# A change to a kernel

A Trainium2 kernel in raw Bass. Each change is traced through the code before it is run; then its result is given, and at the end why.

## The inputs

From the reference program:

~~~python
D_MODEL = 1024
BATCH = 1
SEQ = 512
DEPTH = 2
ATTN_HEADS = 8
HEAD_DIM = 64
ATTN_WIDTH = ATTN_HEADS * HEAD_DIM
DILATED_PATTERNS = ((128, 1), (512, 4), (2048, 16))
REL_BUCKETS = 32
REL_MAX_DISTANCE = 1024
SSD_HEADS = 16
SSD_HEADDIM = 64
SSD_INNER = SSD_HEADS * SSD_HEADDIM
SSD_GROUPS = 2
SSD_STATE = 128
SSD_XBC = SSD_INNER + 2 * SSD_GROUPS * SSD_STATE
SSD_CONV = 7
SSD_CHUNK = 128
SC_WIDTH = 512
SC_CONV = 3
MIX_WIDTH = ATTN_WIDTH + SSD_INNER + SC_WIDTH
N_IN = 3 * ATTN_WIDTH + SSD_INNER + SSD_XBC + 2 * SSD_HEADS + 3 * SC_WIDTH
D_FF = 2816
FFN_CONV = 3
EPS = 1e-6
NEG_INF = -1e30
kernel_name = "hybrid_dilated_ssd_shortconv_encoder"
_drawn_inputs = setup_inputs
def setup_inputs(seed: int = 0) -> dict:
    key = jax.random.key(seed)
    ks = jax.random.split(key, 24)
    nrm = lambda k, shape: jax.random.normal(k, shape, jnp.float32)
    dt0 = jnp.exp(jax.random.uniform(ks[8], (DEPTH, 2, SSD_HEADS), jnp.float32,
                                     math.log(1e-3), math.log(1e-1)))
    return {
        "x": nrm(ks[0], (BATCH, SEQ, D_MODEL)),
        "rel_table": 0.5 * nrm(ks[1], (REL_BUCKETS, ATTN_HEADS)),
        "norm1_g": 1.0 + 0.1 * nrm(ks[2], (DEPTH, D_MODEL)),
        "w_in": nrm(ks[3], (DEPTH, D_MODEL, N_IN)) * D_MODEL ** -0.5,
        "q_norm_g": 1.0 + 0.1 * nrm(ks[4], (DEPTH, HEAD_DIM)),
        "k_norm_g": 1.0 + 0.1 * nrm(ks[5], (DEPTH, HEAD_DIM)),
        "ssd_conv_w": nrm(ks[6], (DEPTH, SSD_CONV, SSD_XBC)) * SSD_CONV ** -0.5,
        "ssd_conv_b": 0.01 * nrm(ks[7], (DEPTH, SSD_XBC)),
        "ssd_dt_bias": dt0 + jnp.log(-jnp.expm1(-dt0)),
        "ssd_a_log": jnp.log(jax.random.uniform(ks[9], (DEPTH, 2, SSD_HEADS), jnp.float32, 1.0, 16.0)),
        "ssd_d": 1.0 + 0.1 * nrm(ks[10], (DEPTH, SSD_HEADS)),
        "ssd_norm_g": 1.0 + 0.1 * nrm(ks[11], (DEPTH, SSD_INNER)),
        "sc_conv_w": nrm(ks[12], (DEPTH, SC_CONV, SC_WIDTH)) * SC_CONV ** -0.5,
        "sc_conv_b": 0.01 * nrm(ks[13], (DEPTH, SC_WIDTH)),
        "w_out": nrm(ks[14], (DEPTH, MIX_WIDTH, D_MODEL)) * MIX_WIDTH ** -0.5,
        "norm2_g": 1.0 + 0.1 * nrm(ks[15], (DEPTH, D_MODEL)),
        "ffn_w_up": nrm(ks[16], (DEPTH, D_MODEL, 2 * D_FF)) * D_MODEL ** -0.5,
        "ffn_conv_w": nrm(ks[17], (DEPTH, FFN_CONV, 2 * D_FF)) * FFN_CONV ** -0.5,
        "ffn_conv_b": 0.01 * nrm(ks[18], (DEPTH, 2 * D_FF)),
        "ffn_w_down": nrm(ks[19], (DEPTH, D_FF, D_MODEL)) * D_FF ** -0.5,
    }
def setup_inputs(seed=0):
    import zlib
    import numpy as np
    out = dict(_drawn_inputs(seed))
    spreads = {}
    factors = {'q_norm_g': 6.744,
     'k_norm_g': 5.996,
     'ssd_conv_b': 3.958,
     'sc_conv_b': 8.0,
     'ffn_conv_b': 6.478}
    for name, (base, spread) in spreads.items():
        noise = np.random.default_rng([zlib.crc32(name.encode()), seed]).standard_normal(out[name].shape)
        drawn = base * np.exp(spread * noise) if base else spread * noise
        out[name] = __import__('jax').numpy.asarray(drawn.astype(out[name].dtype))
    for name, factor in factors.items():
        out[name] = (out[name] * factor).astype(out[name].dtype)
    return out
~~~

## The kernel

This version passes the check below. Parts that the changes do not touch are left out, as marked.

~~~python
import math
from contextlib import ExitStack
import numpy as np
import concourse.bass as bass
from concourse import mybir
F32, F32R = mybir.dt.float32, mybir.dt.float32r
ACT, ALU = mybir.ActivationFunctionType, mybir.AluOpType
P = 128
D_MODEL, SEQ, DEPTH = 1024, 512, 2
HEADS, HEAD_DIM = 8, 64
PATTERNS = ((128, 1), (512, 4), (2048, 16))
BUCKETS, MAX_DISTANCE = 32, 1024
SSD_HEADS, SSD_GROUPS = 16, 2
SSD_TAPS, D_FF = 7, 2816
EPS, NEG = 1e-6, -1e30
ATTN_W, SSD_W, SC_W = 512, 1024, 512
KT = D_MODEL // P
QT = SEQ // P
CHUNK = KT * P
FF_T = D_FF // P
DOWN_C = -(-FF_T // KT)
DIR = 32
# ... lines 23 to 25 left out
C_DT, C_OUT = 44, 46
# ... lines 27 to 39 left out
PA_N1, PA_N2, PA_QG, PA_KG = _cols(KT), _cols(KT), _cols(1), _cols(1)
PA_CONV7, PA_D, PA_SNG = _cols(12 * 8), _cols(8), _cols(8)
PA_SC, PA_FF = _cols(4 * 4), _cols(2 * FF_T * 4)
PA_DTB, PA_ALOG = _cols(64), _cols(64)
PA_N = _at
# ... lines 45 to 50 stand in the diff
    def __call__(self, ins):
        ins.then_inc(self.sem, 1)
        self.n += 1
        self.eng.wait_ge(self.sem, self.value())
    def value(self):
        return self.n if self.turn is None else self.turn[0] * self.turn[1] + self.n
# ... lines 57 to 62 left out
def build_trunk(nc, a):
# ... lines 64 to 66 left out
    def sem(name):
        return ctx.enter_context(nc.semaphore(name))
# ... lines 69 to 79 left out
    X = sb("x_stream", [P, KT, SEQ])
    CON = sb("constants", [P, len(CONSTS), P])
    con = {n: CON[:, i, :] for i, n in enumerate(CONSTS)}
# ... lines 83 to 87 left out
    WLO = sb("w_lo", [P, 2, CHUNK], F32R)
    T = sb("t_normed", [P, 2, SEQ])
    SQ = sb("squares", [P, 2, SEQ])
    RSTD = sb("rstd", [P, SEQ])
    DT = sb("dt", [P, QT, 64])
    DA = sb("dt_a", [P, QT, 64])
    SM = sb("small", [P, 4, QT * 64])
    EW = sb("decays", [P, QT, P])
    WS = sb("state_weights", [P, QT, 64])
    AS = sb("cumsum_columns", [P, QT, 64])
# ... lines 98 to 108 left out
    PTS, BIAS = o1["probs_t"], o1["bias_t"]
    XT, BT, CSHI, CSLO, EA = (o1[n] for n in ("x_tok", "b_tok", "cs_hi", "cs_lo", "exp_cs"))
    o2 = overlay(
        "region_m",
        [("ff_hi", [P, FF_T, SEQ], F32R), ("ff_lo", [P, FF_T, SEQ], F32R), ("ff_gate", [P, 2, SEQ], F32),
         ("ff_val", [P, 2, SEQ], F32), ("ff_silu", [P, SEQ], F32), ("ff_prod", [P, SEQ], F32)],
        [("mh_ssd", [P, 8, SEQ], F32R), ("ml_ssd", [P, 8, SEQ], F32R), ("mh_at", [P, 4, SEQ], F32R),
         ("ml_at", [P, 4, SEQ], F32R), ("mh_sc", [P, 4, SEQ], F32R), ("ml_sc", [P, 4, SEQ], F32R)],
        [("z", [P, 8, SEQ], F32), ("xc", [P, 8, SEQ], F32), ("q", [P, 4, SEQ], F32), ("k", [P, 4, SEQ], F32),
         ("qk_sq", [P, 8, SEQ], F32), ("bc", [P, 4, SEQ], F32), ("v", [P, QT, ATTN_W], F32),
# ... lines 119 to 125 stand in the diff
    )
# ... lines 127 to 137 stand in the diff
    scratch = nc.dram_tensor("bias_rows", [HEADS, P, REL], F32).ap()
    layer_go = sem("layer_go")
    x_stored = sem("x_stored")
    con_landed, x_landed, setup_landed = sem("con_landed"), sem("x_landed"), sem("setup_landed")
    idr_done, eps_done = sem("idr_done"), sem("eps_done")
    bias_mm, bias_row, bias_stored = sem("bias_mm"), sem("bias_row"), sem("bias_stored")
    first_cleared = layer_end = sem("layer_end")
    par_landed = sem("par_landed")
    w_landed = [sem("w_landed0"), sem("w_landed1")]
    w_hi, w_lo = sem("w_hi"), sem("w_lo")
    w_used = sem("w_used")
    evac = [sem("evac0"), sem("evac1")]
    dve_step = sem("dve_step")
    sq_done, ss_done, ln_done, root_done = sem("sq_done"), sem("ss_done"), sem("ln_done"), sem("root_done")
    t_done = sem("t_done")
    n_hi, n_lo = sem("n_hi"), sem("n_lo")
    x_added = sem("x_added")
    tap_first, silu_done = sem("tap_first"), sem("silu_done")
    qk_sq, qk_ss, qk_ln, qk_root, qk_norm = (sem(n) for n in ("qk_sq", "qk_ss", "qk_ln", "qk_root", "qk_norm"))
    v_copied = sem("v_copied")
    cx_tap, sc_hi, sc_lo = sem("cx_tap"), sem("sc_hi_done"), sem("sc_lo_done")
# ... lines 159 to 171 stand in the diff
        return PAR[:, col:col + n] if isinstance(col, int) else PAR[:, bass.ds(col, n)]
    def tile_of(tensor, t):
        if isinstance(t, int):
            return tensor[:, t, :]
        return tensor[:, bass.ds(t, 1), :].rearrange("p a s -> p (a s)")
    def column(d, h):
        return d * DIR + h
    def direction_chunk(j):
        d, i = j % 2, j // 2
        return d, (i if d == 0 else QT - 1 - i)
    def rms_hi(name, k):
        if name in ("norm1", "norm2"):
# ... lines 184 to 190 stand in the diff
        sp.dma_start(CON[:, :, :], a["constants"]).then_inc(con_landed, 16)
        sp.dma_start(X[:, :, :], a["x_t"].rearrange("(k p) s -> p k s", p=P)).then_inc(x_landed, 16)
        sp.dma_start(o2["onehot"][:, :], a["onehot"]).then_inc(setup_landed, 16)
        sp.dma_start(o2["log_count"][:, :], a["log_count"]).then_inc(setup_landed, 16)
        sp.dma_start(o2["table"][:, :], a["rel_table"]).then_inc(setup_landed, 16)
        sp.wait_ge(bias_row, 2)
        sp.dma_start(scratch, o2["bias_row"][:, :].unsqueeze(1).to_broadcast([HEADS, P, REL])).then_inc(bias_stored, 16)
        def load(src, row, b, chunk, n=CHUNK, first=False):
            if not first:
                sp.wait_ge(w_lo, chunk - 1)
# ... lines 201 to 242 left out
    def _(pool):
        g = nc.gpsimd
        def w_low(b, done):
            pool.wait_ge(w_hi, done)
            g.tensor_tensor(WLO[:, b, :], W[:, b, :], WHI[:, b, :].bitcast(F32), ALU.subtract).then_inc(w_lo, 1)
        def low_next(first, count):
            with pool.Fori(0, count // 2) as i:
                for b in range(2):
                    w_low(b, i * 2 + (first + b + 3))
        def rms_low(name, dst):
            for k in range(RMS_TILES[name]):
                at = RMS_BASE[name] + k
                pool.wait_ge(n_hi, at + 1)
                g.tensor_tensor(dst(k), T[:, at % 2, :], rms_hi(name, k).bitcast(F32), ALU.subtract).then_inc(n_lo, 1)
        with pool.Fori(0, DEPTH) as layer:
# ... lines 258 to 260 left out
            pool.sem_inc(ff_lo, 1)
# ... lines 262 to 265 left out
            with pool.Fori(0, 2) as i:
                for j in range(6):
                    w_low(j % 2, i * 6 + (C_SC + j + 3))
                    if j % 3 == 2:
                        t = i * 2 + j // 3
                        pool.wait_ge(sc_hi, t + 2)
                        g.tensor_tensor(tile_of(o2["ml_sc"], t), SCP[:, :], tile_of(o2["mh_sc"], t).bitcast(F32),
                                        ALU.subtract).then_inc(sc_lo, 1)
# ... lines 274 to 279 stand in the diff
                    n, col = grp * 6 + j, column(d, 8 * grp)
                    pool.wait_ge(ws_done, 1)
                    pool.wait_ge(tok_copied, 8)
                    if n >= 2:
                        pool.wait_ge(st_mm, n - 1)
                    g.tensor_tensor(XS[:, j % 2, :].rearrange("p (h e) -> p h e", e=64),
# ... lines 286 to 303 stand in the diff
                    w_low(j % 2, i * 4 + (C_UP + j + 3))
                    if j % 2 == 1:
                        t = i * 2 + j // 2
                        pool.wait_ge(ff_hi, t + 2)
                        g.tensor_tensor(tile_of(FLO, t), FP[:, :], tile_of(FHI, t).bitcast(F32), ALU.subtract)\
                            .then_inc(ff_lo, 1)
            low_next(C_DOWN, DOWN_C * KT - 2)
            pool.drain().then_inc(layer_end, 1)
    @block.scalar
    def _(act):
        sc = nc.scalar
        def w_high(b, landed):
            act.wait_ge(w_landed[b], landed)
            sc.activation(WHI[:, b, :], W[:, b, :], ACT.Copy).then_inc(w_hi, 1)
# ... lines 318 to 337 stand in the diff
        act.wait_ge(eps_done, 2)
        act.wait_ge(x_landed, 16)
        with act.Fori(0, DEPTH) as layer:
            act.wait_ge(layer_go, layer + 1)
# ... lines 342 to 348 stand in the diff
                    act.wait_ge(silu_done, acc_read)
                col = tile * 8 + PA_CONV7
                sc.activation(ACC7[:, b, :], bank(b), ACT.Identity, bias=par(col + 7), scale=par(col + 3)).then_inc(tap_first, 1)
            def silu(b, dst, done):
                act.wait_ge(evac[b], done)
                sc.activation(dst, ACC7[:, b, :], ACT.Silu).then_inc(silu_done, 1)
# ... lines 355 to 389 left out
            with act.Fori(0, 2) as i:
                for j in range(6):
                    t = i * 2 + j // 3
                    high_next(C_SC + j, i, 6)
                    if j % 3 == 0:
                        act.wait_ge(evac[j % 2], i * 3 + (N_SC + j - 2) // 2 + 1)
                        sc.activation(SCC[:, :], bank(j % 2), ACT.Copy).then_inc(evac[j % 2], 1)
                    if j % 3 == 1:
                        act.wait_ge(evac[j % 2], i * 3 + ((N_SC + j) // 2 + 1))
                        act.wait_ge(sc_hi, t + 1)
                        sc.activation(SCA[:, :], CX[:, :], ACT.Identity, bias=par(t * 4 + (PA_SC + 3)),
                                      scale=par(t * 4 + (PA_SC + 1))).then_inc(cx_tap, 1)
            for b in range(2):
                high_next(C_DT + b)
            act.wait_ge(dt_x, 1)
            sc.activation(SM[:, 1, :], SM[:, 1, :], ACT.Exp).then_inc(dt_e, 1)
# ... lines 406 to 411 stand in the diff
                if h >= 2:
                    act.wait_ge(at_pv, h - 1)
                sc.activation(PTS[:, h % 2, :, qt * P:qt * P + P], bank(4 + u % 2).rearrange("p (j i) -> p j i", i=P),
                              ACT.Copy).then_inc(at_ptc, 1)
            def at_out(t):
                act.wait_ge(at_pv, 2 * t + 2)
                sc.activation(o2["mh_at"][:, t, :], bank(6 + t % 2), ACT.Copy).then_inc(at_hi, 1)
# ... lines 419 to 429 left out
            at_out(HEADS // 2 - 1)
            act.wait_ge(cs_mm, 1)
            sc.activation(T[0:64, 0, :], BANK[0:64, 2, :], ACT.Copy).then_inc(cs_row, 1)
# ... lines 433 to 440 stand in the diff
                    dst, src = XT[:, n // 2, (n % 2) * 512:(n % 2) * 512 + 512], bank(5 + n % 2)
# ... lines 442 to 464 stand in the diff
                    high_next(C_UP + j, i, 4)
                    sc.activation((FG, FV)[j % 2][:, pb, :], bank(j % 2), ACT.Identity, bias=par(col + 3), scale=par(col + 1))\
                        .then_inc(ff_tap, 1)
                    if j % 2 == 1:
                        act.wait_ge(evac[0], t + (N_UP // 2 + 1))
                        act.wait_ge(ff_hi, t + 1)
                        sc.activation(FS[:, :], FG[:, pb, :], ACT.Silu).then_inc(ff_silu, 1)
# ... lines 472 to 476 left out
    def _(dve):
# ... lines 478 to 487 left out
        with dve.Fori(0, DEPTH) as layer:
# ... lines 489 to 493 left out
            step = Steps(dve, dve_step)
            def rms(name, src, gain):
                base = RMS_BASE[name]
                dve.wait_ge(root_done, list(RMS_BASE).index(name) + 1)
                for k in range(RMS_TILES[name]):
                    if base + k >= 2:
                        dve.wait_ge(n_lo, base + k - 1)
                    v.scalar_tensor_tensor(T[:, k % 2, :], src(k), par(gain + k), RSTD[:, :], ALU.mult, ALU.mult)\
                        .then_inc(t_done, 1)
            def taps(acc, src, col, offsets, last=None):
                for m, (tap, o) in enumerate(offsets):
                    lo, hi = max(0, -o), SEQ - max(0, o)
                    ins = v.scalar_tensor_tensor(acc[:, lo:hi], src[:, lo + o:hi + o], par(col + tap), acc[:, lo:hi],
# ... lines 507 to 519 left out
            for n in range(8):
                dve.wait_ge(evac[n % 2], (N_QK + n) // 2 + 1)
                src = tile_of((Q, K)[n // 4], n % 4)
                v.tensor_tensor(QKSQ[:, n, :], src, src, ALU.mult).then_inc(qk_sq, 1)
            for n in range(8):
                dve.wait_ge(qk_root, 1)
                src = tile_of((Q, K)[n // 4], n % 4)
# ... lines 527 to 545 left out
            dve.wait_ge(w_used, C_OUT)
            for c in range(QT):
                step(v.tensor_tensor(SM[:, 0, 64 * c:64 * c + 64], BANK[:, 2 + c, 0:64], par(PA_DTB, 64), ALU.add))
            dtf = DT[:, :, :].rearrange("p c n -> p (c n)")
# ... lines 550 to 552 left out
            v.tensor_tensor(SM[:, 1, :], SM[:, 1, :], dtf, ALU.subtract).then_inc(dt_x, 1)
            dve.wait_ge(dt_e, 1)
            v.tensor_scalar(SM[:, 2, :], SM[:, 1, :], 1.0, None, ALU.add).then_inc(dt_w, 1)
            dve.wait_ge(dt_w, 1)
            step(v.tensor_scalar(SM[:, 0, :], SM[:, 2, :], 1.0, None, ALU.subtract))
            step(v.tensor_scalar(daf, SM[:, 0, :], 0.0, None, ALU.is_equal))
            step(v.tensor_tensor(SM[:, 0, :], SM[:, 0, :], daf, ALU.add))
            step(v.reciprocal(SM[:, 0, :], SM[:, 0, :]))
            dve.wait_ge(dt_ln, 1)
            step(v.tensor_tensor(SM[:, 3, :], SM[:, 3, :], daf, ALU.add))
# ... lines 563 to 568 stand in the diff
            def at_neg_max(u):
                h, qt = u // 4, u % 4
                dve.wait_ge(at_qk, u + 1)
# ... lines 572 to 574 left out
                at = SEQ - P - P * qt
                v.tensor_tensor_reduce(S[:, u % 2, :], bank(2 + u % 2), BIAS[:, h % 2, at:at + SEQ], scale=-1.0, scalar=3e38,
                                       op0=ALU.add, op1=ALU.min, accum_out=NEGMAX[:, u % 4:u % 4 + 1]).then_inc(at_neg, 1)
            def at_normalize(u):
                dve.wait_ge(at_exp, u + 1)
                col = slice(u % 4, u % 4 + 1)
                step(v.reciprocal(RDEN[:, col], DEN[:, col]))
                v.tensor_scalar(PR[:, u % 2, :], PR[:, u % 2, :], RDEN[:, col], None, ALU.mult).then_inc(at_p, 1)
# ... lines 583 to 592 left out
                    at_low(u // 8 - 1)
            at_low(HEADS // 2 - 1)
            dve.wait_ge(cs_hi, 1)
# ... lines 596 to 631 stand in the diff
                    v.tensor_tensor(chunks(CB[:, d, :]), chunks(bank(6)),
                                    con[("le", "ge")[d]].unsqueeze(1).to_broadcast([P, QT, P]), ALU.mult).then_inc(cb_done, 1)
                dve.wait_ge(cb_done, 2 * grp + 2)
                for j in range(6):
                    (d, c), i, n = direction_chunk(j), j // 2, 6 * grp + j
                    if i == 0:
                        dve.wait_ge(st_mm, n + 1)
# ... lines 639 to 645 stand in the diff
                                         SIN[:, d, i - 1, :].rearrange("p (h e) -> p h e", e=64),
                                         EW[:, c, col:col + 8].unsqueeze(2).to_broadcast([P, 8, 64]), ALU.mult))
                    dve.wait_ge(st_mm, n + 1)
                    v.tensor_tensor(SIN[:, d, i, :], bank(j % 2), T[:, d, :], ALU.add).then_inc(sin_done, 1)
                h0 = 8 * grp
                seg(h0)
                for hh in range(8):
                    if hh < 7:
                        seg(h0 + hh + 1)
                    weigh(h0 + hh)
# ... lines 656 to 665 stand in the diff
                for j in range(4):
                    b, pb, t = j % 2, j // 2, i * 2 + j // 2
                    dve.wait_ge(ff_tap, i * 4 + (j + 1))
                    taps((FG, FV)[b][:, pb, :], bank(b), i * 16 + (PA_FF + 4 * j), [(0, -1), (2, 1)], last=evac[b])
                    if b == 1:
                        dve.wait_ge(evac[b], t + (N_UP // 2 + 1))
                        dve.wait_ge(ff_silu, t + 1)
                        dve.wait_ge(ff_lo, t + 1)
# ... lines 674 to 676 left out
            with dve.Fori(0, KT // 2) as i:
                for b in range(2):
                    dve.wait_ge(w_used, i * (2 * DOWN_C) + (C_DOWN + DOWN_C * (b + 1)))
                    v.tensor_tensor(tile_of(X, i * 2 + b), bank(b), tile_of(X, i * 2 + b), ALU.add).then_inc(evac[b], 1)
            dve.drain().then_inc(layer_end, 1)
    @block.tensor
    def _(pe):
        mm, transpose = nc.tensor.matmul, nc.tensor.transpose
# ... lines 685 to 690 left out
        def products(out, blocks, start, stop):
            for k, (whi, wlo, hhi, hlo) in enumerate(blocks):
                for p, (l, r) in enumerate(((whi, hhi), (whi, hlo), (wlo, hhi))):
                    ins = mm(out, l, r, start=start and k == 0 and p == 0, stop=stop and k == len(blocks) - 1 and p == 2)
            return ins
        def chunk_blocks(b, hs, n=KT):
            at = [slice(P * k, P * k + P) for k in range(n)]
            return [(WHI[:, b, at[k]], WLO[:, b, at[k]], *hs(k)) for k in range(n)]
        def normed(k):
            return HHI[:, k, :], HLO[:, k, :]
        def tiles(c0, n0, count):
            with pe.Fori(0, count // 2) as i:
                for b in range(2):
                    pe.wait_ge(w_lo, i * 2 + (c0 + b + 1))
# ... lines 705 to 721 stand in the diff
                products(bank(b), chunk_blocks(b, normed), True, True).then_inc(w_used, 1)
            tiles(2, 2, C_QK - 2)
            tiles(C_QK, N_QK, 8)
            for j in range(4):
                pe.wait_ge(w_lo, C_V + j + 1)
                for c in range(QT):
                    at = slice(P * c, P * c + P)
                    blocks = [(HHI[:, 2 * j + k, at], HLO[:, 2 * j + k, at], WHI[:, j % 2, 512 * k:512 * k + 512],
                               WLO[:, j % 2, 512 * k:512 * k + 512]) for k in range(2)]
                    ins = products(bank(2 + c), blocks, j == 0, j == 3)
                ins.then_inc(w_used, 1)
            for n in range(8):
# ... lines 734 to 736 left out
                mm(bank(6 + n % 2), con["headones"], QKSQ[:, n, :], start=True, stop=True).then_inc(qk_ss, 1)
# ... lines 738 to 740 left out
            for j in range(2):
                pe.wait_ge(w_lo, C_DT + j + 1)
                for c in range(QT):
                    at = slice(P * c, P * c + P)
                    blocks = [(HHI[:, 4 * j + k, at], HLO[:, 4 * j + k, at], WHI[:, j, 64 * k:64 * k + 64],
                               WLO[:, j, 64 * k:64 * k + 64]) for k in range(4)]
                    ins = products(BANK[:, 2 + c, 0:64], blocks, j == 0, j == 1)
# ... lines 748 to 755 left out
            def turn(u):
# ... lines 757 to 759 left out
                for j in range(QT):
                    ins = transpose(BANK[:, 4 + u % 2, P * j:P * j + P], PR[:, u % 2, P * j:P * j + P], con["ident"])
                ins.then_inc(at_tr, 1)
            def pv(h):
                t, half = h // 2, 64 * (h % 2)
# ... lines 765 to 767 left out
                for j in range(QT):
                    ins = mm(BANK[half:half + 64, 6 + t % 2, :], V[:, j, 64 * h:64 * h + 64], PTS[:, h % 2, j, :],
# ... lines 770 to 784 left out
            for c in range(QT):
                for d in range(2):
                    ins = mm(BANK[DIR * d:DIR * d + DIR, 2, P * c:P * c + P], DA[:, c, DIR * d:DIR * d + DIR],
                             con[("le", "ge")[d]], start=True, stop=True)
            ins.then_inc(cs_mm, 1)
            for c in range(QT):
# ... lines 791 to 793 left out
                ins = mm(BANK[:, 4, P * c + 64:P * c + P], con["ones"], DA[:, c, :], start=True, stop=True)
            ins.then_inc(dec_mm, 1)
            pe.wait_ge(cs_row, 1)
            for c in range(QT):
                ins = transpose(BANK[:, 3, 64 * c:64 * c + 64], T[0:64, 0, P * c:P * c + P], con["ident"][0:64, 0:64])
            ins.then_inc(cs_tr, 1)
            for n in range(10):
                if n >= 2:
                    pe.wait_ge(tok_copied, n - 1)
                for m in range(4):
                    if n < 8:
                        src = XC[:, 4 * (n % 2) + m, P * (n // 2):P * (n // 2) + P]
                    else:
                        c = 2 * (n - 8) + m // 2
                        src = BC[:, m % 2, P * c:P * c + P]
                    ins = transpose(BANK[:, 5 + n % 2, P * m:P * m + P], src, con["ident"])
# ... lines 810 to 833 stand in the diff
                        ins = mm(BANK[:, d, P * c:P * c + P], SIN[:, d, i, at], BC[:, 2 + grp, P * c:P * c + P],
                                 start=True, stop=True)
                ins.then_inc(yo_mm, 1)
            pe.wait_ge(cs_lo, 1)
            pe.wait_ge(cs_col, 1)
            pe.wait_ge(dec_exp, 1)
# ... lines 840 to 852 stand in the diff
                    pe.wait_ge(xs_done, n + 1)
                    if j >= 2:
                        pe.wait_ge(sin_done, n - 1)
                    mm(bank(j % 2), BT[:, c, P * grp:P * grp + P], XS[:, j % 2, :], start=True, stop=True).then_inc(st_mm, 1)
# ... lines 857 to 888 stand in the diff
                        products(bank(b), chunk_blocks(s, lambda k: (FHI[:, KT * j + k, :], FLO[:, KT * j + k, :]), n),
                                 j == 0, j == DOWN_C - 1).then_inc(w_used, 1)
            pe.drain().then_inc(layer_end, 1)
    ctx.close()
def _blocks(w, n_blocks):
    layers, rows, cols = w.shape
    k = rows // P
    chunks = -(-k // n_blocks)
    b = w.reshape(layers, k, P, cols // P, P).transpose(0, 3, 2, 1, 4)
    if chunks * n_blocks != k:
        b = np.concatenate([b, np.zeros(b.shape[:3] + (chunks * n_blocks - k, P), b.dtype)], axis=3)
    b = b.reshape(layers, cols // P, P, chunks, n_blocks * P).transpose(0, 1, 3, 2, 4)
    return np.ascontiguousarray(b.reshape(layers, cols // P * chunks, P, n_blocks * P))
# ... lines 902 to 917 left out
    return np.ascontiguousarray(np.stack([made[n] for n in CONSTS], axis=1).astype(np.float32))
def kernel(x, rel_table, norm1_g, w_in, q_norm_g, k_norm_g, ssd_conv_w, ssd_conv_b, ssd_dt_bias, ssd_a_log, ssd_d,
# ... lines 920 to 927 left out
    sc = np.stack([_blocks(m, KT) for m in (wc, wxin, wb)], axis=2).reshape(DEPTH, 12, P, CHUNK)
# ... lines 929 to 935 left out
    def columns(m):
# ... lines 937 to 942 left out
    conv_ff = np.stack(np.split(conv_ff, 2, axis=2), axis=3)
    params = np.concatenate([p.reshape(DEPTH, P, -1) for p in (
        columns(f(norm1_g)[:, None]), columns(f(norm2_g)[:, None]),
        np.concatenate([f(q_norm_g)] * 2, axis=1)[:, :, None], np.concatenate([f(k_norm_g)] * 2, axis=1)[:, :, None],
        conv7, columns(np.repeat(f(ssd_d), SSD_W // SSD_HEADS, axis=1)[:, None]), columns(f(ssd_norm_g)[:, None]),
        conv_sc, conv_ff,
# ... lines 949 to 960 stand in the diff
    arrays = {n: np.ascontiguousarray(m) for n, m in arrays.items()}
    nc = bacc.Bacc("TRN2", target_bir_lowering=False, num_devices=1)
    aps = {n: nc.dram_tensor(n, m.shape, mybir.dt.from_np(m.dtype), kind="ExternalInput").ap() for n, m in arrays.items()}
    aps["out_t"] = nc.dram_tensor("out_t", (D_MODEL, SEQ), F32, kind="ExternalOutput").ap()
# ... lines 965 to 967 left out
~~~

## The check

Each version is built for the chip and then run in the instruction-level simulator with its race detector on. The run must end, and the outputs must be finite and agree with the reference within bounds. A version can fail by a data race, a semaphore race, a deadlock, NaN or inf, wrong values, a read of memory that it has not written, or a refusal by the build. The simulator fills memory that was never written with NaN and refuses most reads of bytes that still belong to an earlier tile.

## Change 1, to the kernel above

~~~diff
--- before.py
+++ after.py
@@ -45,6 +45,9 @@
 CONSTS = ("ident", "ones", "le", "ge", "gt", "lt", "headones")
 RMS_BASE = {"norm1": 0, "ssd0": 8, "ssd1": 12, "norm2": 16}
 RMS_TILES = {"norm1": KT, "ssd0": 4, "ssd1": 4, "norm2": KT}
+OUT_ORDER = [(m, j) for j in range(2) for m in range(6)] + [(m, j) for m in (6, 7) for j in range(2)]
+def x_ready(k):
+    return OUT_ORDER.index((k, 1)) + 1
 class Steps:
     def __init__(self, eng, sem):
         self.eng, self.sem, self.n, self.turn = eng, sem, 0, None
@@ -119,7 +122,7 @@
          ("conv_acc", [P, 2, SEQ], F32), ("sc_c", [P, SEQ], F32), ("sc_cx", [P, SEQ], F32),
          ("sc_acc", [P, SEQ], F32), ("sc_prod", [P, SEQ], F32)],
         [("pad_a", [P, 36, SEQ], F32), ("cb", [P, 2, SEQ], F32), ("s_in", [P, 2, 3, SEQ], F32),
-         ("x_scaled", [P, 2, SEQ], F32), ("e", [P, 2, 2, SEQ], F32)],
+         ("x_scaled", [P, 2, SEQ], F32), ("e", [P, 2, 2, SEQ], F32), ("g", [P, 2, SEQ], F32)],
         [("pad_b", [P, 40, SEQ], F32), ("scores", [P, 2, SEQ], F32), ("probs", [P, 2, SEQ], F32)],
         [("pad_c", [P, 42, SEQ], F32), ("onehot", [BUCKETS, REL], F32), ("log_count", [HEADS, REL], F32), ("table", [BUCKETS, HEADS], F32),
          ("bias_row", [HEADS, REL], F32)],
@@ -127,11 +130,11 @@
     FHI, FLO, FG, FV, FS, FP = (o2[n] for n in ("ff_hi", "ff_lo", "ff_gate", "ff_val", "ff_silu", "ff_prod"))
     Z, XC, Q, K, QKSQ, BC, V = (o2[n] for n in ("z", "xc", "q", "k", "qk_sq", "bc", "v"))
     ACC7, SCC, CX, SCA, SCP = (o2[n] for n in ("conv_acc", "sc_c", "sc_cx", "sc_acc", "sc_prod"))
-    CB, SIN, XS, E = (o2[n] for n in ("cb", "s_in", "x_scaled", "e"))
+    CB, SIN, XS, E, G = (o2[n] for n in ("cb", "s_in", "x_scaled", "e", "g"))
     S, PR = o2["scores"], o2["probs"]
     def mixed(part, k):
-        where = "at" if k < 4 else "ssd" if k < 12 else "sc"
-        return o2[f"m{part}_{where}"][:, k - (0 if k < 4 else 4 if k < 12 else 12), :]
+        where = "at" if k < 4 else "sc" if k < 8 else "ssd"
+        return o2[f"m{part}_{where}"][:, k - (0 if k < 4 else 4 if k < 8 else 8), :]
     BANK = ctx.enter_context(nc.psum_tensor("banks", [P, 8, SEQ], F32))
     def bank(i):
         return BANK[:, i, :]
@@ -159,13 +162,15 @@
     bias_landed = [sem("bias_landed0"), sem("bias_landed1")]
     at_qk, at_neg, at_exp, at_p = sem("at_qk"), sem("at_neg"), sem("at_exp"), sem("at_p")
     at_tr, at_ptc, at_pv, at_hi, at_lo = sem("at_tr"), sem("at_ptc"), sem("at_pv"), sem("at_hi"), sem("at_lo")
-    dt_x, dt_e, dt_w, dt_ln, a_exp, da_done = (sem(n) for n in ("dt_x", "dt_e", "dt_w", "dt_ln", "a_exp", "da_done"))
+    dt_x, dt_e, dt_w, dt_ln, a_exp, dt_done, lndt_done, da_done = (
+        sem(n) for n in ("dt_x", "dt_e", "dt_w", "dt_ln", "a_exp", "dt_done", "lndt_done", "da_done"))
     cs_mm, cs_row, cs_hi, cs_lo, cs_tr, cs_col = (sem(n) for n in ("cs_mm", "cs_row", "cs_hi_done", "cs_lo_done", "cs_tr", "cs_col"))
     dec_mm, dec_exp, ws_done = sem("dec_mm"), sem("dec_exp"), sem("ws_done")
     tok_tr, tok_copied = sem("tok_tr"), sem("tok_copied")
     cb_mm, cb_done, xs_done, st_mm, sin_done = (sem(n) for n in ("cb_mm", "cb_done", "xs_done", "st_mm", "sin_done"))
-    ab_mm, seg_done, clamp_done, e_done, ea_done = (sem(n) for n in ("ab_mm", "seg_done", "clamp_done", "e_done", "ea_done"))
-    g_done, gs_done, y_mm, yo_mm, y_comb = (sem(n) for n in ("g_done", "gs_done", "y_mm", "yo_mm", "y_comb"))
+    ab_mm, seg_done, e_done, ea_done = (sem(n) for n in ("ab_mm", "seg_done", "e_done", "ea_done"))
+    g_done, gs_done, y_mm, yo_mm, y_read, t_read, y_comb = (
+        sem(n) for n in ("g_done", "gs_done", "y_mm", "yo_mm", "y_read", "t_read", "y_comb"))
     ff_tap, ff_silu, ff_hi, ff_lo = (sem(n) for n in ("ff_tap", "ff_silu_done", "ff_hi_done", "ff_lo_done"))
     last_cleared = ff_lo
     def par(col, n=1):
@@ -184,7 +189,7 @@
             return HHI[:, k, :]
         return o2["mh_ssd"][:, 4 * int(name[-1]) + k, :]
     def rms_bank(name):
-        return bank(6 if name[0] == "n" else 0)
+        return bank(7 if name == "ssd1" else 6)
     block = ctx.enter_context(nc.Block())
     @block.sync
     def _(sp):
@@ -274,6 +279,11 @@
             for b in range(2):
                 w_low(b, C_DT + b + 3)
             pool.wait_ge(sc_lo, 5)
+            def output(t):
+                pool.wait_ge(y_read, t + 1)
+                g.tensor_tensor(XC[:, t, 0:SEQ - P], XC[:, t, 0:SEQ - P], T[:, 1, 0:SEQ - P], ALU.add).then_inc(t_read, 1)
+                pool.wait_ge(t_read, t + 1)
+                g.tensor_tensor(Z[:, t, :], Z[:, t, :], XC[:, t, :], ALU.mult).then_inc(y_comb, 1)
             for grp in range(SSD_GROUPS):
                 for j in range(6):
                     d, c = direction_chunk(j)
@@ -286,18 +296,20 @@
                                     XT[:, c, 512 * grp:512 * grp + 512].rearrange("p (h e) -> p h e", e=64),
                                     WS[:, c, col:col + 8].unsqueeze(2).to_broadcast([P, 8, 64]), ALU.mult)\
                         .then_inc(xs_done, 1)
-                for hh in range(8 + 1):
+                for hh in range(8):
                     h = 8 * grp + hh
-                    if hh < 8:
-                        for d in range(2):
-                            pool.wait_ge(seg_done, 2 * h + d + 1)
-                            g.tensor_scalar(E[:, d, h % 2, :], E[:, d, h % 2, :], 0.0, None, ALU.min).then_inc(clamp_done, 1)
-                    if hh >= 1:
-                        pool.wait_ge(g_done, h)
-                        g.tensor_tensor(E[:, 0, (h - 1) % 2, :], E[:, 0, (h - 1) % 2, :], E[:, 1, (h - 1) % 2, :], ALU.add)\
-                            .then_inc(gs_done, 1)
-                rms_low(f"ssd{grp}", lambda k: o2["ml_ssd"][:, 4 * grp + k, :])
-            low_next(C_OUT, 2 * KT)
+                    pool.wait_ge(g_done, h + 1)
+                    if h >= 2:
+                        pool.wait_ge(y_mm, h - 1)
+                    g.tensor_tensor(G[:, h % 2, :], E[:, h % 2, 0, :], E[:, h % 2, 1, :], ALU.add).then_inc(gs_done, 1)
+                    if hh % 2 == 0 and hh:
+                        output(h // 2 - 1)
+                output(4 * grp + 3)
+            rms_low("ssd0", lambda k: o2["ml_ssd"][:, k, :])
+            for b in range(2):
+                w_low(b, C_OUT + b + 3)
+            rms_low("ssd1", lambda k: o2["ml_ssd"][:, 4 + k, :])
+            low_next(C_OUT + 2, 2 * KT - 2)
             rms_low("norm2", lambda k: HLO[:, k, :])
             with pool.Fori(0, FF_T // 2) as i:
                 for j in range(4):
@@ -318,20 +330,19 @@
         def high_next(c, i=0, step=0):
             act.wait_ge(w_used, i * step + (c + 1))
             w_high(c % 2, i * (8 * step) + 16 * (c // 2 + 2))
-        def rms(name, src, mean_scale, ready=None):
-            base, n = RMS_BASE[name], RMS_TILES[name]
-            for k in range(n):
-                if ready is not None:
-                    ready(k)
-                if base + k >= 2:
-                    act.wait_ge(ss_done, base + k - 1)
-                sc.activation(SQ[:, k % 2, :], src(k), ACT.Square).then_inc(sq_done, 1)
-            act.wait_ge(ss_done, base + n)
+        def rms_square(name, k, src):
+            at = RMS_BASE[name] + k
+            if at >= 2:
+                act.wait_ge(ss_done, at - 1)
+            sc.activation(SQ[:, at % 2, :], src, ACT.Square).then_inc(sq_done, 1)
+        def rms_root(name, mean_scale):
+            act.wait_ge(ss_done, RMS_BASE[name] + RMS_TILES[name])
             sc.activation(RSTD[:, :], rms_bank(name), ACT.Ln, bias=EPSC[:, 0:1], scale=mean_scale).then_inc(ln_done, 1)
             act.wait_ge(ln_done, list(RMS_BASE).index(name) + 1)
             sc.activation(RSTD[:, :], RSTD[:, :], ACT.Exp, scale=-0.5).then_inc(root_done, 1)
-            for k in range(n):
-                act.wait_ge(t_done, base + k + 1)
+        def rms_high(name):
+            for k in range(RMS_TILES[name]):
+                act.wait_ge(t_done, RMS_BASE[name] + k + 1)
                 sc.activation(rms_hi(name, k), T[:, k % 2, :], ACT.Copy).then_inc(n_hi, 1)
         act.wait_ge(con_landed, 16)
         sc.activation(IDR[:, :], con["ident"], ACT.Copy).then_inc(idr_done, 1)
@@ -342,7 +353,10 @@
             act.nop(nofuse=True)
             act.wait_ge(par_landed, 16)
             w_high(0, 16)
-            rms("norm1", lambda k: X[:, k, :], 1.0 / D_MODEL)
+            for k in range(KT):
+                rms_square("norm1", k, X[:, k, :])
+            rms_root("norm1", 1.0 / D_MODEL)
+            rms_high("norm1")
             w_high(1, 16)
             def centre_tap(b, tile, acc_read=None):
                 if acc_read is not None:
@@ -406,6 +420,8 @@
             sc.activation(par(PA_ALOG, 64), par(PA_ALOG, 64), ACT.Exp).then_inc(a_exp, 1)
             act.wait_ge(dt_w, 1)
             sc.activation(SM[:, 3, :], SM[:, 2, :], ACT.Ln).then_inc(dt_ln, 1)
+            act.wait_ge(dt_done, 1)
+            sc.activation(SM[:, 2, :], SM[:, 2, :], ACT.Ln).then_inc(lndt_done, 1)
             def at_evac(u):
                 h, qt = u // 4, u % 4
                 act.wait_ge(at_tr, u + 1)
@@ -433,8 +449,6 @@
             sc.activation(CSHI[0:64, :], BANK[0:64, 2, :], ACT.Copy).then_inc(cs_hi, 1)
             act.wait_ge(dec_mm, 1)
             sc.activation(EW[:, :, :], bank(4).rearrange("p (c n) -> p c n", n=P), ACT.Exp).then_inc(dec_exp, 1)
-            act.wait_ge(cs_tr, 1)
-            sc.activation(AS[:, :, :], BANK[:, 3, 0:256].rearrange("p (c n) -> p c n", n=64), ACT.Copy).then_inc(cs_col, 1)
             for n in range(10):
                 act.wait_ge(tok_tr, n + 1)
                 if n < 8:
@@ -442,23 +456,35 @@
                 else:
                     dst, src = BT[:, 2 * (n - 8):2 * (n - 8) + 2, :], bank(5 + n % 2).rearrange("p (c n) -> p c n", n=256)
                 sc.activation(dst, src, ACT.Copy).then_inc(tok_copied, 1)
-            for grp in range(SSD_GROUPS):
-                for hh in range(8):
-                    h = 8 * grp + hh
-                    half = 64 * (h % 2)
-                    for d in range(2):
-                        if h >= 4:
-                            act.wait_ge(y_comb, h // 2 - 1)
-                        act.wait_ge(seg_done, 2 * h + d + 1)
-                        sc.activation(EA[half:half + 64, d, (h // 2) % 2, :], BANK[half:half + 64, 2 + 2 * (h % 2) + d, :],
-                                      ACT.Exp).then_inc(ea_done, 1)
-                        act.wait_ge(clamp_done, 2 * h + d + 1)
-                        sc.activation(E[:, d, h % 2, :], E[:, d, h % 2, :], ACT.Exp).then_inc(e_done, 1)
-                rms(f"ssd{grp}", lambda k: Z[:, 4 * grp + k, :], 1.0 / 512, lambda k: act.wait_ge(y_comb, 4 * grp + k + 1))
-            with act.Fori(0, KT) as i:
-                for b in range(2):
-                    high_next(C_OUT + b, i, 2)
-            rms("norm2", lambda k: X[:, k, :], 1.0 / D_MODEL, lambda k: act.wait_ge(x_added, k + 1))
+            for h in range(SSD_HEADS):
+                half = slice(64 * (h % 2), 64 * (h % 2) + 64)
+                act.wait_ge(seg_done, h + 1)
+                sc.activation(E[:, h % 2, :, :], E[:, h % 2, :, :], ACT.Exp).then_inc(e_done, 1)
+                if h >= 4:
+                    act.wait_ge(y_read, h // 2 - 1)
+                sc.activation(EA[half, (h // 2) % 2, :, :], BANK[half, 2 + 2 * (h % 2):4 + 2 * (h % 2), :], ACT.Exp)\
+                    .then_inc(ea_done, 1)
+            for t in range(8):
+                act.wait_ge(y_comb, t + 1)
+                rms_square(f"ssd{t // 4}", t % 4, Z[:, t, :])
+            rms_root("ssd0", 1.0 * SSD_GROUPS / SSD_W)
+            rms_high("ssd0")
+            high_next(C_OUT)
+            high_next(C_OUT + 1)
+            rms_root("ssd1", 1.0 * SSD_GROUPS / SSD_W)
+            rms_high("ssd1")
+            for n in range(2, 2 * KT):
+                high_next(C_OUT + n)
+                for k in range(KT):
+                    if x_ready(k) == n:
+                        act.wait_ge(x_added, k + 1)
+                        rms_square("norm2", k, X[:, k, :])
+            for k in range(KT):
+                if x_ready(k) >= 2 * KT:
+                    act.wait_ge(x_added, k + 1)
+                    rms_square("norm2", k, X[:, k, :])
+            rms_root("norm2", 1.0 / D_MODEL)
+            rms_high("norm2")
             with act.Fori(0, FF_T // 2) as i:
                 for j in range(4):
                     pb, t, col = j // 2, i * 2 + j // 2, i * 16 + (PA_FF + 4 * j)
@@ -563,6 +589,7 @@
             step(v.tensor_tensor(SM[:, 3, :], SM[:, 3, :], SM[:, 0, :], ALU.mult))
             step(v.tensor_tensor(SM[:, 3, :], SM[:, 3, :], SM[:, 1, :], ALU.mult))
             step(v.tensor_tensor(dtf, dtf, SM[:, 3, :], ALU.add))
+            v.tensor_scalar(SM[:, 2, :], dtf, 1e-37, None, ALU.max).then_inc(dt_done, 1)
             dve.wait_ge(a_exp, 1)
             v.scalar_tensor_tensor(DA[:, :, :], DT[:, :, :], -1.0, par(PA_ALOG, 64).unsqueeze(1).to_broadcast([P, QT, 64]),
                                    ALU.mult, ALU.mult).then_inc(da_done, 1)
@@ -596,36 +623,36 @@
             v.tensor_tensor(CSLO[0:64, :], BANK[0:64, 2, :], CSHI[0:64, :].bitcast(F32), ALU.subtract).then_inc(cs_lo, 1)
             dve.wait_ge(dec_exp, 1)
             v.tensor_tensor(WS[:, :, :], EW[:, :, 0:64], DT[:, :, :], ALU.mult).then_inc(ws_done, 1)
+            dve.wait_ge(cs_tr, 1)
+            dve.wait_ge(lndt_done, 1)
+            v.tensor_tensor(AS[:, :, :].rearrange("p c n -> p (c n)"), BANK[:, 3, 0:256], SM[:, 2, :], ALU.subtract)\
+                .then_inc(cs_col, 1)
             dve.wait_ge(cs_col, 1)
             def chunks(x):
                 return x.rearrange("p (c l) -> p c l", l=P)
             def seg(h):
-                for d in range(2):
-                    dve.wait_ge(ab_mm, 2 * h + d + 1)
-                    if h >= 2:
-                        dve.wait_ge(y_mm, h - 1)
-                    col = column(d, h)
-                    v.tensor_tensor(chunks(E[:, d, h % 2, :]), chunks(bank(2 + 2 * (h % 2) + d)),
-                                    AS[:, :, col:col + 1].to_broadcast([P, QT, P]), ALU.subtract).then_inc(seg_done, 1)
+                dve.wait_ge(ab_mm, h + 1)
+                if h >= 2:
+                    dve.wait_ge(gs_done, h - 1)
+                columns = AS[:, :, h:h + DIR + 1:DIR].rearrange("p c d -> p d c").unsqueeze(3).to_broadcast([P, 2, QT, P])
+                v.tensor_tensor(E[:, h % 2, :, :].rearrange("p d (c l) -> p d c l", l=P),
+                                BANK[:, 2 + 2 * (h % 2):4 + 2 * (h % 2), :].rearrange("p d (c l) -> p d c l", l=P),
+                                columns, ALU.subtract).then_inc(seg_done, 1)
             def weigh(h):
-                for d in range(2):
-                    dve.wait_ge(e_done, 2 * h + d + 1)
-                    for c in range(QT):
-                        at = slice(P * c, P * c + P)
-                        ins = v.scalar_tensor_tensor(E[:, d, h % 2, at], E[:, d, h % 2, at], DT[:, c, column(d, h):column(d, h) + 1],
-                                                     CB[:, d, at], ALU.mult, ALU.mult)
-                ins.then_inc(g_done, 1)
+                dve.wait_ge(e_done, h + 1)
+                v.scalar_tensor_tensor(E[:, h % 2, :, :], E[:, h % 2, :, :], 3e38, CB[:, :, :], ALU.min, ALU.mult)\
+                    .then_inc(g_done, 1)
             def combine(t):
                 dve.wait_ge(y_mm, 2 * t + 2)
                 step(v.scalar_tensor_tensor(XC[:, t, :], XC[:, t, :], par(PA_D + t), bank(6 + t % 2), ALU.mult, ALU.add))
                 dve.wait_ge(yo_mm, t + 1)
-                dve.wait_ge(ea_done, 4 * t + 4)
+                dve.wait_ge(ea_done, 2 * t + 2)
                 spans = (slice(P, SEQ), slice(0, SEQ - P))
+                if t:
+                    dve.wait_ge(t_read, t)
                 for d in range(2):
-                    step(v.tensor_tensor(T[:, d, spans[d]], BANK[:, d, spans[d]], EA[:, d, t % 2, spans[d]], ALU.mult))
-                for d in range(2):
-                    step(v.tensor_tensor(XC[:, t, spans[d]], XC[:, t, spans[d]], T[:, d, spans[d]], ALU.add))
-                v.tensor_tensor(Z[:, t, :], Z[:, t, :], XC[:, t, :], ALU.mult).then_inc(y_comb, 1)
+                    step(v.tensor_tensor(T[:, d, spans[d]], BANK[:, d, spans[d]], EA[:, t % 2, d, spans[d]], ALU.mult))
+                v.tensor_tensor(XC[:, t, spans[0]], XC[:, t, spans[0]], T[:, 0, spans[0]], ALU.add).then_inc(y_read, 1)
             for grp in range(SSD_GROUPS):
                 dve.wait_ge(cb_mm, grp + 1)
                 for d in range(2):
@@ -639,7 +666,8 @@
                         v.tensor_copy(SIN[:, d, 0, :], bank(j % 2)).then_inc(sin_done, 1)
                         continue
                     if grp:
-                        dve.wait_ge(n_lo, RMS_BASE["ssd1"])
+                        dve.wait_ge(y_read, 4)
+                        dve.wait_ge(t_read, 4)
                     col = 64 + column(d, 8 * grp)
                     dve.wait_ge(sin_done, n - 1)
                     step(v.tensor_tensor(T[:, d, :].rearrange("p (h e) -> p h e", e=64),
@@ -656,10 +684,12 @@
                     if hh % 2 == 0 and hh:
                         combine((h0 + hh) // 2 - 1)
                 combine(4 * grp + 3)
+            dve.wait_ge(t_read, 8)
+            for grp in range(SSD_GROUPS):
                 rms(f"ssd{grp}", lambda k: Z[:, 4 * grp + k, :], PA_SNG + 4 * grp)
             for m in range(KT):
-                dve.wait_ge(w_used, C_OUT + 2 * m + 2)
-                v.tensor_tensor(X[:, m, :], bank(m % 2), X[:, m, :], ALU.add).then_inc(x_added, 1)
+                dve.wait_ge(w_used, C_OUT + OUT_ORDER.index((m, 1)) + 1)
+                v.tensor_tensor(X[:, m, :], bank(m % 6), X[:, m, :], ALU.add).then_inc(x_added, 1)
             rms("norm2", lambda k: X[:, k, :], PA_N2)
             with dve.Fori(0, FF_T // 2) as i:
                 step.enter(i, 6)
@@ -705,17 +735,14 @@
                     if n0:
                         pe.wait_ge(evac[b], i + n0 // 2)
                     products(bank(b), chunk_blocks(b, normed), True, True).then_inc(w_used, 1)
-        def rms(name, before=None):
-            base, n = RMS_BASE[name], RMS_TILES[name]
-            if before is not None:
-                before()
-            for k in range(n):
-                pe.wait_ge(sq_done, base + k + 1)
-                mm(rms_bank(name), con["ones"], SQ[:, k % 2, :], start=k == 0, stop=k == n - 1).then_inc(ss_done, 1)
+        def rms_sum(name, k):
+            pe.wait_ge(sq_done, RMS_BASE[name] + k + 1)
+            mm(rms_bank(name), con["ones"], SQ[:, k % 2, :], start=k == 0, stop=k == RMS_TILES[name] - 1).then_inc(ss_done, 1)
         with pe.Fori(0, DEPTH) as layer:
             pe.wait_ge(layer_go, layer + 1)
             pe.nop(nofuse=True)
-            rms("norm1")
+            for k in range(KT):
+                rms_sum("norm1", k)
             pe.wait_ge(n_lo, KT)
             for b in range(2):
                 pe.wait_ge(w_lo, b + 1)
@@ -810,24 +837,24 @@
                 ins.then_inc(tok_tr, 1)
             def row_sums(h):
                 if h >= 2:
-                    pe.wait_ge(seg_done, 2 * h - 2)
-                    pe.wait_ge(ea_done, 2 * h - 2)
+                    pe.wait_ge(ea_done, h - 1)
                 for d in range(2):
                     row = IDR[0:64, column(d, h):column(d, h) + 1].to_broadcast([64, P])
                     mm(bank(2 + 2 * (h % 2) + d), row, CSHI[0:64, :], start=True, stop=False)
-                    mm(bank(2 + 2 * (h % 2) + d), row, CSLO[0:64, :], start=False, stop=True).then_inc(ab_mm, 1)
+                    ins = mm(bank(2 + 2 * (h % 2) + d), row, CSLO[0:64, :], start=False, stop=True)
+                ins.then_inc(ab_mm, 1)
             def within(h):
                 t, half, grp = h // 2, 64 * (h % 2), h // 8
                 pe.wait_ge(gs_done, h + 1)
                 if t >= 2:
-                    pe.wait_ge(y_comb, t - 1)
+                    pe.wait_ge(y_read, t - 1)
                 for c in range(QT):
                     ins = mm(BANK[half:half + 64, 6 + t % 2, P * c:P * c + P], XT[:, c, 64 * h:64 * h + 64],
-                             E[:, 0, h % 2, P * c:P * c + P], start=True, stop=True)
+                             G[:, h % 2, P * c:P * c + P], start=True, stop=True)
                 ins.then_inc(y_mm, 1)
             def from_states(t):
                 grp, at = t // 4, slice(P * (t % 4), P * (t % 4) + P)
-                pe.wait_ge(y_comb, t) if t else None
+                pe.wait_ge(y_read, t) if t else None
                 for i in range(QT - 1):
                     for d in range(2):
                         c = i + 1 if d == 0 else QT - 2 - i
@@ -840,13 +867,11 @@
             for grp in range(SSD_GROUPS):
                 pe.wait_ge(tok_copied, 10)
                 if grp:
-                    pe.wait_ge(y_comb, 4 * grp)
+                    pe.wait_ge(y_read, 4 * grp)
                 for c in range(QT):
                     at = slice(P * c, P * c + P)
                     ins = mm(BANK[:, 6, at], BC[:, grp, at], BC[:, 2 + grp, at], start=True, stop=True)
                 ins.then_inc(cb_mm, 1)
-                if grp:
-                    pe.wait_ge(root_done, 1 + grp)
                 for j in range(6):
                     d, c = direction_chunk(j)
                     n = 6 * grp + j
@@ -857,32 +882,47 @@
                 pe.wait_ge(cb_done, 2 * grp + 2)
                 pe.wait_ge(sin_done, 6 * grp + 6)
                 row_sums(8 * grp)
+                row_sums(8 * grp + 1)
                 for hh in range(8):
                     h = 8 * grp + hh
-                    if hh < 7:
-                        row_sums(h + 1)
                     if hh % 2 == 0:
                         from_states(h // 2)
                     within(h)
-                rms(f"ssd{grp}", lambda: pe.wait_ge(y_comb, 4 * grp + 4))
-            pe.wait_ge(n_lo, RMS_BASE["norm2"])
+                    if hh < 6:
+                        row_sums(h + 2)
+            def out_products(n):
+                m, j = OUT_ORDER[n]
+                pe.wait_ge(w_lo, C_OUT + n + 1)
+                if m >= 6:
+                    pe.wait_ge(x_added, m - 5)
+                products(bank(m % 6), chunk_blocks(n % 2, lambda k: (mixed("h", 8 * j + k), mixed("l", 8 * j + k))),
+                         j == 0, j == 1).then_inc(w_used, 1)
             pe.wait_ge(sc_lo, 5)
             pe.wait_ge(at_lo, 4)
-            for m in range(KT):
-                if m >= 2:
-                    pe.wait_ge(x_added, m - 1)
-                for j in range(2):
-                    pe.wait_ge(w_lo, C_OUT + 2 * m + j + 1)
-                    products(bank(m % 2), chunk_blocks(j, lambda k: (mixed("h", 8 * j + k), mixed("l", 8 * j + k))),
-                             j == 0, j == 1).then_inc(w_used, 1)
-            rms("norm2")
+            pe.wait_ge(y_read, 8)
+            pe.wait_ge(ea_done, SSD_HEADS)
+            out_products(0)
+            for t in range(8):
+                rms_sum(f"ssd{t // 4}", t % 4)
+            for n in range(1, 2 * KT):
+                if n == 6:
+                    pe.wait_ge(n_lo, RMS_BASE["norm2"])
+                out_products(n)
+                for k in range(KT):
+                    if x_ready(k) == n:
+                        if k == 0:
+                            pe.wait_ge(ln_done, 2)
+                        rms_sum("norm2", k)
+            for k in range(KT):
+                if x_ready(k) >= 2 * KT:
+                    rms_sum("norm2", k)
             pe.wait_ge(n_lo, RMS_BASE["norm2"] + KT)
             tiles(C_UP, N_UP, 2 * FF_T)
-            pe.wait_ge(ff_lo, FF_T + 1)
             with pe.Fori(0, KT // 2) as i:
                 for b in range(2):
                     pe.wait_ge(evac[b], i + N_DOWN // 2)
                     for j in range(DOWN_C):
+                        pe.wait_ge(ff_lo, min(KT * (j + 1), FF_T) + 1)
                         s = (DOWN_C * b + j) % 2
                         pe.wait_ge(w_lo, i * (2 * DOWN_C) + (C_DOWN + DOWN_C * b + j + 1))
                         n = min(KT, FF_T - KT * j)
@@ -949,12 +989,14 @@
         rows(padded(f(ssd_dt_bias).reshape(DEPTH, 32))), rows(padded(f(ssd_a_log).reshape(DEPTH, 32))),
     )], axis=2)
     assert params.shape[2] == PA_N
+    w_o = np.concatenate([f(w_out)[:, :512], f(w_out)[:, 1536:], f(w_out)[:, 512:1536]], axis=1)
+    w_o = _blocks(w_o, KT)[:, [2 * m + j for m, j in OUT_ORDER]]
     onehot, log_count = _bias_constants()
     arrays = {
         "constants": _constants(), "x_t": f(x)[0].T, "onehot": onehot, "log_count": log_count,
         "rel_table": f(rel_table), "params": params,
         "w_in": win.reshape(-1, P, CHUNK), "w_dt": wd,
-        "w_out": _blocks(f(w_out), KT).reshape(-1, P, CHUNK),
+        "w_out": w_o.reshape(-1, P, CHUNK),
         "w_up": up.reshape(-1, P, CHUNK),
         "w_down": _blocks(f(ffn_w_down), KT).reshape(-1, P, CHUNK),
     }
~~~

### Trace

1. Hunks in order.
- `OUT_ORDER`, `x_ready`: order of 16 output chunks.
- `g` `[P,2,SEQ]` is appended to one alternative of region_m; `mixed` becomes at, sc, ssd.
- Semaphores: dt_done, lndt_done, y_read, t_read come in; clamp_done goes.
- `rms_bank`: bank 7 for ssd1, bank 6 otherwise.
- Pool: clamps go, G sum and `output(t)` come in; ssd lows move behind both groups.
- ACT: rms is split into square/root/high; second Ln; AS copy removed; E/EA handle both directions at once; the out loop is unrolled.
- DVE: max into SM 2, AS subtraction, merged seg/weigh, shorter combine, x_added order.
- PE: row_sums two ahead, `out_products`, banks 0-5, `ff_lo` per down chunk.
- Host: w_out rows and chunks are permuted.

2. Does `OUT_ORDER` match the weights? n=0..5 are (0..5,0), n=6..11 are (0..5,1), then (6,0),(6,1),(7,0),(7,1). x_ready(0..5)=7..12, x_ready(6)=14, x_ready(7)=16. The host row order is 0:512, 1536:, 512:1536, which is at, sc, ssd. `mixed` gives k<4 at, k<8 sc, the rest ssd. `_blocks` has 2 chunks per column tile, so index 2m+j is right. Closed.

3. Space and overlay. The alternative with E ended at 36+2+6+2+4=50 tiles; ff also ends at 22+22+2+2+1+1=50. G occupies tiles 50-51, so growth is at most 4 KiB. Printed buffers: X 16, CON 3.5, WLO 8, T 4, SQ 4, RSTD 2, DT 1, DA 1, SM 4, EW 2, WS 1, AS 1. W and WHI are declared in left-out lines, so the total cannot be formed exactly. With them at 8 each and region one near 32, the sum including 104 is about 200 KiB, below the 208 KiB that the Trainium skill's SBUF page gives as usable.

4. dt path. `v.tensor_scalar(SM[:, 2, :], dtf, 1e-37, None, ALU.max)` follows a step on dtf. The old SM 2 was read by ACT's Ln (dt_ln awaited) and by a stepped DVE op. ACT waits dt_done, DVE waits lndt_done. 1e-37 is a normal fp32 number, so Ln is finite. AS is (c n), 256 wide, as are bank 3 and SM 2. PE waits cs_col before `row_sums(0)` overwrites bank 3. The exponent becomes row - column + ln dt, which replaces the DT factor of the old weigh. Closed.

5. Is seg's operand legal? `AS[:, :, h:h + DIR + 1:DIR]` picks h and h+32; at h=15 the slice end is 48, within 64. It is permuted to p d c and broadcast to [P,2,4,128]: three free dims. The Trainium skill's scalar-operand page calls this instruction's layout three 3-D patterns; the partition comes separately. One input is PSUM over two banks, and the advanced page allows reading several banks in one instruction. Weigh has [P,2,512] for both tensors and an immediate. No refusal seen.

6. Does removing the clamp let inf through? At masked positions row - column is positive. dt_bias gives dt around 1e-3 to 0.1 before the projection's spread and A reaches 16, so 128 positions can sum past 88 and Exp can give inf. Weigh applies `3e38, CB[:, :, :], ALU.min, ALU.mult`: inf becomes 3e38, and CB there is a finite score times a mask 0, so the product is 0. At unmasked positions the exponent is at most about ln dt. Nothing non-finite reaches G. An inf does sit in E for a while; the stated check asks for finite outputs. This remains the main residual doubt.

7. Head pipeline, h=0..3. PE: row_sums(0), row_sums(1), from_states(0), within(0) on gs_done 1, row_sums(2) on ea_done 1, within(1), row_sums(3). DVE: seg(0), seg(1), weigh(0), seg(2) (ab_mm 3, gs_done 1), weigh(1), seg(3) (ab_mm 4, gs_done 2), weigh(2), combine(0) (y_mm 2, yo_mm 1, ea_done 2). Pool sums 0, 1, 2, then output(0) on y_read 1. PE's from_states(1) waits y_read 1, which that combine provides. No cycle.

8. Middle and end of a group. At hh=6 DVE runs seg(7), needing row_sums(7), which PE issues after within(5). ACT's EA(6) waits y_read 2, given at hh=4. combine(3) needs t_read 3, from output(2) at Pool's hh=6. Group 1: row_sums(8) needs ea_done 7, row_sums(9) needs 8. ACT at h=8 needs y_read 3. All are reachable.

9. Slots there. E slot h%2 is rewritten after gs_done h-1, Pool's read of h-2. G slot is rewritten after y_mm h-1. EA slot is rewritten after y_read t-1. Banks 2-5: row_sums waits ea_done h-1, and EA follows seg_done, so DVE and ACT do not meet on a bank and PE writes after both.

10. Is T[:,1] raced between Pool and DVE? Combine waits `t_read, t` before T is written. Group 1's state scan waits y_read 4 and t_read 4, and rms waits t_read 8. XC: the first span is added by DVE before y_read, the second by Pool after it, and `pool.wait_ge(t_read, t + 1)` orders the Z product. Closed.

11. Group 1 banks. `cb_mm` into bank 6 waits y_read 4 (t=2 used it); states into banks 0/1 follow the same wait. The dropped root_done wait guarded bank 0's statistics, which no longer live there. within(8) follows cb_done 4. Fine.

12. Norm phase. PE waits y_read 8 and ea_done 16, runs out_products(0), then eight rms_sums into banks 6 and 7. ACT squares tiles at=8..15 on y_comb, with SQ guarded by ss_done at-1. RSTD for ssd1 is rewritten only after rms_high("ssd0") has seen t_done 12. mh_ssd overlays Z tile by tile: high k follows t_done of k, and all squares are done; ml_ssd overlays XC, whose last reader is Pool itself, before y_comb.

13. Weights and deadlock. ACT's high_next(C_OUT), (C_OUT+1) need out_products 0 and 1; PE's own wait on n_lo 16 comes at n=6. Pool makes chunks C_OUT+2,3, then ssd1 lows, then low_next waits C_OUT+5..C_OUT+18: 14 chunks, total 16 as before. PE's n=4 needs high_next(C_OUT+2), after rms_high("ssd1"), whose root needs only sums already issued. No cycle.

14. norm2 interleave. n=7: out_products(7), then rms_sum 0 behind ln_done 2, which frees bank 6. ACT at n=7 needs w_used C_OUT+8, already given, and x_added 1, on w_used C_OUT+7. k=6 at n=14 and k=7 in the tail agree on both engines. Bank 0 is reused at n=12 behind x_added 1, bank 1 at n=14 behind 2. Open groups 0-5 and the statistics each have their own bank, so no `first_mm` clears another's bits.

15. Down waits are 9, 17, 23 for j=0,1,2. Pool's initial increment plus one per tile makes tile t count t+2, so tiles 0-7, 8-15, 16-21 are covered. Pool's ff loop needs only up-chunk use, which precedes this; no loop of waits.

16. Weighing: no data race, cycle or wrong value was found. The riskiest new access is the unclamped Exp, closed by weigh's min with 3e38 before the zero mask; next is shared T[:,1], closed by t_read. Forecast: it passes, with some doubt over the transient inf and the three-dim broadcast.

Verdict before the run: it passes the check (chance of passing: 82 in 100).

### Result

The version produced NaN or inf.

~~~text
NonfiniteError: dt.float32@sb_e_set:[[2048, 128], [1, 1024]]_acted has 158 nonfinite elements, 0.12054443359375%
~~~

## Trying a fix

Step 6 found the unclamped Exp but trusted weigh's 3e38 to repair it; the check stops at the ScalarE result. 1024 elements on 128 partitions is `E[:, h % 2, :, :]`, and 158 of those 131072 are 0.1205 percent. `seg` must bound the exponent before `seg_done`, high enough to leave unmasked entries, including ln dt, unchanged.

~~~diff
--- before.py
+++ after.py
@@ -636,7 +636,8 @@
                     dve.wait_ge(gs_done, h - 1)
                 columns = AS[:, :, h:h + DIR + 1:DIR].rearrange("p c d -> p d c").unsqueeze(3).to_broadcast([P, 2, QT, P])
-                v.tensor_tensor(E[:, h % 2, :, :].rearrange("p d (c l) -> p d c l", l=P),
-                                BANK[:, 2 + 2 * (h % 2):4 + 2 * (h % 2), :].rearrange("p d (c l) -> p d c l", l=P),
-                                columns, ALU.subtract).then_inc(seg_done, 1)
+                step(v.tensor_tensor(E[:, h % 2, :, :].rearrange("p d (c l) -> p d c l", l=P),
+                                     BANK[:, 2 + 2 * (h % 2):4 + 2 * (h % 2), :].rearrange("p d (c l) -> p d c l", l=P),
+                                     columns, ALU.subtract))
+                v.tensor_scalar(E[:, h % 2, :, :], E[:, h % 2, :, :], 80.0, None, ALU.min).then_inc(seg_done, 1)
             def weigh(h):
                 dve.wait_ge(e_done, h + 1)
~~~

Exp of at most 80 is about 5.5e34, finite in fp32, and the zero mask in CB removes it. Unmasked exponents stay near or below ln dt, so their values do not change. The step orders the subtraction before the in-place min, and `seg_done` still follows the bank read. No buffer is added; 16 steps per layer are, which the shorter combine had freed. A later fault hidden by the early stop is the remaining risk. Chance of passing: 83 in 100.

The patched version passed the check.

The run confirms that bounding the argument in `seg` removes the nonfinite Exp and that nothing hidden behind it fails; the patched version was not run on a chip. The patch cures the fault. It gives up a single-pass `seg`: each head gains an in-place minimum and a wait on VectorE. With exp near 5.5e34 at most, `weigh`'s 3e38 no longer binds and could go.

## Why change 1 failed

The deciding rule comes from the check: a version fails by "NaN or inf", and the message shows that this covers an intermediate that an activation writes, not only the outputs. The version before the change met it because Pool's `ALU.min` with 0.0 ran on `E`, and ACT waited for `clamp_done`, ahead of the Exp.

On a chip, the ScalarE page gives exp(+Inf) as +Inf; for a finite argument that overflows, inf is an assumption. If it is inf, `ALU.min` makes 3e38 and the mask makes 0, so likely only the checker objects; not run.

The trace in hindsight. Step 6 found the place and closed it wrongly. It wrote "inf becomes 3e38" and "An inf does sit in E for a while; the stated check asks for finite outputs", although the check also lists "NaN or inf" among the failures without limiting it to the outputs. The clamp's position decides: `ALU.min` stands in `weigh`, after `e_done`, when the Exp has already written. The printed `ssd_a_log`, up to log 16, and `ssd_dt_bias`, up to dt 0.1, give decay 1.6 per position before the projection widens it, about 200 over 127 positions, so overflow was computable. Step 16 named this as the riskiest access and still forecast a pass.

Step 5's "No refusal seen" was right: the patched version keeps `seg`'s subtraction operands and passes. Step 3's end at tiles 50-51 holds, and 8 KiB each for W and WHI fits their use beside `WLO`; its region-one size rests on left-out lines.

To carry over. When a change moves a clamp from before an Exp to after it, bound the Exp's argument over masked elements too, from the printed inputs, and hold every intermediate that an activation writes, not only the outputs, to a check that lists "NaN or inf" as a failure.
